# A change to a kernel

A Trainium2 kernel in Tile. Each change is traced through the code before it is run; then its result is given, and at the end why.

## The inputs

From the reference program:

~~~python
D_MODEL = 1024
BATCH = 1
SEQ = 256
DEPTH = 2
MIX_WIDTH = D_MODEL
POOL_WIDTH = MIX_WIDTH // 2
POOL_WINDOWS = (2, 4, 8, 16)
POOL_GROUPS = len(POOL_WINDOWS)
POOL_GC = POOL_WIDTH // POOL_GROUPS
N_HEADS = 4
QK_NOPE = 128
QK_ROPE = 64
V_HEAD = 128
QK_HEAD = QK_NOPE + QK_ROPE
MLA_WIDTH = N_HEADS * V_HEAD
Q_LORA = 384
KV_LORA = 256
ROPE_THETA = 10000.0
SOFTMAX_SCALE = 1.0 / math.sqrt(QK_HEAD)
Q_BLOCK = 128
IN_COLS = POOL_WIDTH + Q_LORA + KV_LORA + QK_ROPE
D_FF = 2816
N_SUBLAYERS = 3
EPS = 1e-6
DEPTH_2 = 1
D_MIX = D_MODEL
D_SSM = D_MIX // 2
D_ATTN = D_MIX - D_SSM
SSM_GROUP = 16
N_SSM_GROUPS = D_SSM // SSM_GROUP
SSM_STATE = 64
DT_MIN = 1e-3
DT_MAX = 1e-1
HEAD_DIM = 64
N_HEADS_2 = D_ATTN // HEAD_DIM
MOBA_BLOCK = 256
MOBA_TOPK = 3
Q_CHUNK = 16
D_FF_2 = -(-8 * D_MODEL // (3 * 256)) * 256
RMS_EPS = 1e-6
_first_inputs = second_inputs
_narrow_inputs = second_inputs
_drawn_inputs = setup_inputs
def setup_inputs(seed=0):
    out = dict(first_inputs(seed))
    for name, value in second_inputs(seed + 1).items():
        if name != "x":
            out[name + "_2"] = value
    return out
def setup_inputs(seed=0):
    import zlib
    import numpy as np
    out = dict(_drawn_inputs(seed))
    spreads = {}
    factors = {'q_a_norm': 3.371, 'ssm_a_re_2': 2.887}
    for name, (base, spread) in spreads.items():
        noise = np.random.default_rng([zlib.crc32(name.encode()), seed]).standard_normal(out[name].shape)
        drawn = base * np.exp(spread * noise) if base else spread * noise
        out[name] = __import__('jax').numpy.asarray(drawn.astype(out[name].dtype))
    for name, factor in factors.items():
        out[name] = (out[name] * factor).astype(out[name].dtype)
    return out
~~~

## The kernel

This version passes the check below. Parts that the changes do not touch are left out, as marked.

~~~python
import math
from contextlib import ExitStack
import numpy as np
import concourse.bass as bass
import concourse.tile as tile
from concourse import mybir
from concourse._compat import with_exitstack
F32 = mybir.dt.float32
F32R = mybir.dt.float32r
I32 = mybir.dt.int32
AF = mybir.ActivationFunctionType
ALU = mybir.AluOpType
AX = mybir.AxisListType
PSUM = bass.MemoryType.PSUM
P = 128
D = 1024
S = 256
F = 2816
NF = F // P
ND = D // P
EPS = 1e-6
NEG = -1.0e30
WCH = 2048
ROWS = {}
_n = 0
for _name, _r in (
    ("c", 8), ("ffn1_norm", 16), ("mix_norm", 16), ("ffn2_norm", 16), ("pool_scale", 8),
    ("q_a_norm", 6), ("kv_a_norm", 4), ("final_norm", 8), ("g_pre_mix_2", 8), ("b_glu_2", 4),
    ("g_ssm_out_2", 4), ("g_attn_out_2", 4), ("g_post_mix_2", 8), ("g_pre_ffn_2", 8),
    ("ssm_d_2", 4), ("ssm_a_re_2", 16), ("ssm_a_im_2", 16), ("ssm_log_dt_2", 16), ("ada_b", 144),
# ... lines 31 to 33 left out
NROWS = -(-_n // P) * P
ADA_PARTS = [(0, 1), (0, 0), (0, 2), (0, 4), (0, 3), (0, 5), (0, 7), (0, 6), (0, 8), (1, 1), (1, 0), (1, 2),
             (1, 4), (1, 3), (1, 5), (1, 7), (1, 6), (1, 8)]
C_ID, C_PERM, C_MASK, C_SEL, C_INV, C_SGN, C_CNT = 0, 128, 256, 640, 644, 645, 646
NCONST = C_CNT + 4 * 16
@with_exitstack
def kernel_body(ctx: ExitStack, tc: tile.TileContext, a: dict, out: bass.AP):
    nc = tc.nc
    dve, act, pool, pe, sp = nc.vector, nc.scalar, nc.gpsimd, nc.tensor, nc.sync
    keep = ctx.enter_context(tc.tile_pool(name="keep", bufs=1))
    wraw = ctx.enter_context(tc.tile_pool(name="wraw", bufs=4))
    whi = ctx.enter_context(tc.tile_pool(name="whi", bufs=3))
    wlo = ctx.enter_context(tc.tile_pool(name="wlo", bufs=2))
    tmp = ctx.enter_context(tc.tile_pool(name="tmp", bufs=2))
    sml = ctx.enter_context(tc.tile_pool(name="sml", bufs=2))
    pm = ctx.enter_context(tc.tile_pool(name="pm", bufs=2, space=PSUM))
    ps = ctx.enter_context(tc.tile_pool(name="ps", bufs=4, space=PSUM))
    early = ExitStack()
    wada = early.enter_context(tc.tile_pool(name="wada", bufs=1))
    def kt(shape, name, dt=F32):
        return keep.tile(shape, dt, name=name, tag=name)
    def big():
        return pm.tile([P, 2, 512], F32, name="pmt", tag="pmt")
    def bank():
        return ps.tile([P, 512], F32, name="pst", tag="pst")
    def mm(o, l, r, st, sp_):
        pe.matmul(o, l, r, start=st, stop=sp_)
    def mm3(o, wh, wl, xh, xl, st, sp_):
        mm(o, wh, xh, st, False)
        mm(o, wh, xl, False, False)
        mm(o, wl, xh, False, sp_)
    cst = kt([P, NCONST], "cst")
    sp.dma_start(cst, a["cst"])
    setup = ExitStack()
    first = setup.enter_context(tc.tile_pool(name="first", bufs=1))
    rows = first.tile([P, NROWS // P, P], F32, name="rows", tag="rows")
    sp.dma_start(rows, a["rows"].rearrange("(b p) c -> p b c", p=P))
    posi = first.tile([P, S], I32, name="posi", tag="posi", bufs=1)
# ... lines 72 to 79 left out
    for b in range(NROWS // P):
        t = bank()
        pe.transpose(t[:, :P], rows[:, b, :], ident)
        act.copy(cols[:, b * P:(b + 1) * P], t[:, :P])
    def col(name, i=0, n=None):
        r0, r = ROWS[name]
        n = r if n is None else n
        return cols[:, r0 + i:r0 + i + n]
    c_act = kt([P, 8], "c_act")
    act.activation(c_act, col("c"), AF.Silu)
    mods = [kt([P, 9, 8], f"mod{l}") for l in range(2)]
    stream = []
    def add_w(src, key):
        stream.append((key, src))
    def add_ada(i):
        for k in range(8):
            stream.append(("ada", i, k))
    ada_state = {}
    def ada_step(e):
        _, g, k = e
        raw = wraw.tile([P, WCH], F32, name="raw", tag="raw")
        sp.dma_start(raw, a["ada_w"][g, k])
        if k == 0:
            ada_state["acc"] = wada.tile([P, WCH], F32, name="adacc", tag="adacc", bufs=1)
# ... lines 104 to 108 left out
        if k < 7:
            return
        pt = bank()
        for s in range(4):
            mm(pt[32 * s:32 * s + 32, :], ones[:, :32], acc[:, s * 512:(s + 1) * 512], True, True)
        row = wada.tile([P, 512], F32, name="adrow", tag="adrow", bufs=1)
        act.copy(row, pt)
        pc = bank()
        for i in range(4):
            mm(pc[:, 4 * i:4 * i + 4], row[:, i * P:(i + 1) * P], sel4, True, True)
        for gi in range(2):
            l, p = ADA_PARTS[2 * g + gi]
# ... lines 121 to 125 left out
                in1=bb.rearrange("p (h i) -> p h i", h=2), op=ALU.add)
    ready = {}
    state = {"i": 0}
    cur = {}
    def pump_one():
        e = stream[state["i"]]
        state["i"] += 1
        if e[0] == "ada":
            ada_step(e)
            return
        key, src = e
        n = 1
        for d_ in src.shape[1:]:
            n *= d_
        raw = wraw.tile([P, WCH], F32, name="raw", tag="raw")
        sp.dma_start(raw[:, :n], src)
        h = whi.tile([P, WCH], F32R, name="whi", tag="whi")
        act.copy(h[:, :n], raw[:, :n])
        lo = wlo.tile([P, WCH], F32R, name="wlo", tag="wlo")
        dve.tensor_tensor(out=lo[:, :n], in0=raw[:, :n], in1=h[:, :n].bitcast(F32), op=ALU.subtract)
        ready[key] = (h, lo)
    AHEAD = 2
    def pump_to(key):
        idx = next(j for j in range(len(stream)) if stream[j][0] == key)
        seen = 0
        tgt = idx + 1
        while tgt < len(stream) and seen < AHEAD:
            if stream[tgt][0] != "ada":
                seen += 1
            tgt += 1
        while state["i"] < tgt:
            pump_one()
    def weight(key, **dims):
        pump_to(key)
        h, lo = ready.pop(key)
        return h, lo
    def mix(wl, al):
        na, nw = len(al), len(wl)
        j = 0
        for i, w in enumerate(wl):
            while j < na and (j * nw) <= i * na:
                stream.append(al[j])
                j += 1
            stream.append(w)
        stream.extend(al[j:])
    def collect(fn, *args):
        k = len(stream)
        fn(*args)
        r = stream[k:]
        del stream[k:]
        return r
    def ffn_gu(tag, w):
        return [((tag, "gu", f), w[f].rearrange("p g k c -> p (g k c)")) for f in range(NF)]
    def ffn_dn(tag, w):
        return [((tag, "dn", d, h), w[d, :, 11 * h:11 * h + 11].rearrange("p f c -> p (f c)"))
                for d in range(ND) for h in range(2)]
    def mix1(l):
        r = [(("m", l, "z", i), a["w_in"][l, i].rearrange("p m k c -> p (m k c)")) for i in range(3)]
        r.append((("m", l, "kv"), a["w_kv_b"][l]))
        r += [(("m", l, "z", i), a["w_in"][l, i].rearrange("p m k c -> p (m k c)")) for i in (3, 4)]
        r += [(("m", l, "q", i), a["w_q_b"][l, i].rearrange("p m k c -> p (m k c)")) for i in range(2)]
        r += [(("m", l, "o", g, i), a["w_out"][l, g, i].rearrange("p m k c -> p (m k c)"))
              for g in range(2) for i in range(2)]
        return r
# ... lines 190 to 216 left out
    mh = kt([P, ND, 258], "mh", F32R)
    ml = kt([P, ND, 258], "ml", F32R)
    pool.memset(mh[:, :, 256:258].bitcast(F32), 0.0)
    pool.memset(ml[:, :, 256:258].bitcast(F32), 0.0)
    def split(hi, lo, src, scale=None):
        if scale is None:
            act.copy(hi, src)
            dve.tensor_tensor(out=lo, in0=src, in1=hi.bitcast(F32), op=ALU.subtract)
        else:
            act.activation(hi, src, AF.Copy, scale=scale)
            dve.scalar_tensor_tensor(out=lo, in0=src, scalar=scale, in1=hi.bitcast(F32),
                                     op0=ALU.mult, op1=ALU.subtract)
    def scaled_gain(name, i, l, part):
        g = sml.tile([P, 8], F32, name="gsc", tag="gsc", bufs=3)
        dve.scalar_tensor_tensor(out=g, in0=mods[l][:, part, :], scalar=1.0, in1=col(name, i, 8),
                                 op0=ALU.add, op1=ALU.mult)
        return g
    def gate_col(l, part, f):
        g = sml.tile([P, 8], F32, name="gate", tag="gate", bufs=3)
        dve.tensor_scalar(out=g, in0=mods[l][:, part, :], scalar1=f, scalar2=None, op0=ALU.mult)
        return g
    def shift_in(l, part):
        act.copy(mh[:, :, 256:257], mods[l][:, part, :].unsqueeze(2))
        dve.tensor_tensor(out=ml[:, :, 256:257], in0=mods[l][:, part, :].unsqueeze(2),
                          in1=mh[:, :, 256:257].bitcast(F32), op=ALU.subtract)
    class SumSq:
        def __init__(self, tag="ssq"):
            self.t = tmp.tile([P, S], F32, name=tag, tag=tag, bufs=2 if tag == "ssq" else 1)
            self.first = True
        def add(self, src, scale=1.0, bias=0.0):
            if self.first:
                act.activation(self.t, src, AF.Square, scale=scale, bias=bias)
                self.first = False
            else:
                q = tmp.tile([P, S], F32, name="sq", tag="sq", bufs=2)
                act.activation(q, src, AF.Square, scale=scale, bias=bias)
                pool.tensor_tensor(out=self.t, in0=self.t, in1=q, op=ALU.add)
        def mean(self, n):
            pt = bank()
            for b in range(2):
                mm(pt[:, b:b + 1], self.t[:, b * P:(b + 1) * P], ones[:, 0:1], True, True)
            v = sml.tile([P, 2], F32, name="msq", tag="msq", bufs=4)
            dve.tensor_scalar(out=v, in0=pt[:, 0:2], scalar1=1.0 / n, scalar2=None, op0=ALU.mult)
            return v
    def rsqrt(v, n=2):
        e = sml.tile([P, n], F32, name="rs_e", tag="rs_e", bufs=4)
        dve.tensor_scalar(out=e, in0=v, scalar1=EPS, scalar2=None, op0=ALU.add)
        u = sml.tile([P, n], F32, name="rs_u", tag="rs_u", bufs=4)
        y = sml.tile([P, n], F32, name="rs_y", tag="rs_y", bufs=6)
        dve.tensor_scalar(out=u.bitcast(I32), in0=e.bitcast(I32), scalar1=1, scalar2=None,
                          op0=ALU.logical_shift_right)
        dve.tensor_scalar(out=y.bitcast(I32), in0=u.bitcast(I32), scalar1=-1.0, scalar2=float(0x5F3759DF),
                          op0=ALU.mult, op1=ALU.add)
        for _ in range(3):
            dve.tensor_tensor(out=u, in0=y, in1=y, op=ALU.mult)
            dve.scalar_tensor_tensor(out=u, in0=u, scalar=-0.5, in1=e, op0=ALU.mult, op1=ALU.mult)
            dve.scalar_tensor_tensor(out=y, in0=u, scalar=1.5, in1=y, op0=ALU.add, op1=ALU.mult)
        return y
    def spread(y):
        dg = tmp.tile([P, S], F32, name="diag", tag="diag", bufs=2)
        for b in range(2):
            dve.tensor_scalar(out=dg[:, b * P:(b + 1) * P], in0=ident, scalar1=y[:, b:b + 1],
                              scalar2=None, op0=ALU.mult)
        pt = bank()
        mm(pt[:, :S], ones, dg, True, True)
        r = tmp.tile([P, S], F32, name="rrep", tag="rrep", bufs=4)
        act.copy(r, pt[:, :S])
        return r
    def over_tokens(r):
        return r.unsqueeze(1).to_broadcast([P, 2, S])
    def ffn_up(tag, r, shifted, gh, gl):
        N = 258 if shifted else 256
        for f in range(NF):
            wh, wl = weight((tag, "gu", f))
            wh = wh.rearrange("p (g k c) -> p g k c", g=2, k=8)
            wl = wl.rearrange("p (g k c) -> p g k c", g=2, k=8)
            pt = big()
            for g in range(2):
                for k in range(8):
                    mm3(pt[:, g, :N], wh[:, g, k], wl[:, g, k], mh[:, k, :N], ml[:, k, :N], k == 0, k == 7)
            t = cur["p"].tile([P, 2, S], F32, name="t_gu", tag="t_gu", bufs=2)
            dve.tensor_tensor(out=t, in0=pt[:, :, :S], in1=over_tokens(r), op=ALU.mult)
            sg = tmp.tile([P, S], F32, name="t_s", tag="t_s", bufs=2)
            gg = cur["p"].tile([P, S], F32, name="t_g", tag="t_g", bufs=2)
            if shifted:
                bc = sml.tile([P, 2], F32, name="bc", tag="bc", bufs=3)
                dve.tensor_copy(bc.unsqueeze(2), pt[:, :, 256:257])
                act.activation(sg, t[:, 0], AF.Silu, bias=bc[:, 0:1])
                dve.scalar_tensor_tensor(out=gg, in0=t[:, 1], scalar=bc[:, 1:2], in1=sg,
                                         op0=ALU.add, op1=ALU.mult)
            else:
                act.activation(sg, t[:, 0], AF.Silu)
                dve.tensor_tensor(out=gg, in0=t[:, 1], in1=sg, op=ALU.mult)
            split(gh[:, f], gl[:, f], gg)
    def ffn_down(tag, gh, gl, after):
        for d in range(ND):
            pt = big()
            for h in range(2):
                wh, wl = weight((tag, "dn", d, h))
                for j in range(11):
                    f = 11 * h + j
                    mm3(pt[:, 0, :S], wh[:, j * P:(j + 1) * P], wl[:, j * P:(j + 1) * P],
                        gh[:, f], gl[:, f], f == 0, f == NF - 1)
            after(d, pt[:, 0, :S])
    def residual(gate, gsc, ssq):
        def after(d, pt):
            dve.scalar_tensor_tensor(out=x[:, d], in0=pt, scalar=gate[:, d:d + 1], in1=x[:, d],
                                     op0=ALU.mult, op1=ALU.add)
            ssq.add(x[:, d])
            split(mh[:, d, :S], ml[:, d, :S], x[:, d], gsc[:, d:d + 1])
        return after
    TWO_PI = 2.0 * math.pi
    PI1 = 6.28125
    PI2 = float(np.float32(np.floor((TWO_PI - PI1) * 2.0 ** 21) / 2.0 ** 21))
    PI3 = float(np.float32(TWO_PI - PI1 - PI2))
    MAGIC = 1.5 * 2.0 ** 23
    HALF = float(np.float32(math.pi / 2))
    PIF = 3.1415925
    def sincos(ang, sin_out, cos_out, shape, pool_):
# ... lines 336 to 343 left out
        dve.tensor_scalar(out=r, in0=r, scalar1=PIF, scalar2=-PIF, op0=ALU.min, op1=ALU.max)
        act.activation(sin_out, r, AF.Sin)
        dve.tensor_scalar(out=k, in0=r, scalar1=-1.0, scalar2=None, op0=ALU.mult)
        dve.tensor_tensor(out=k, in0=k, in1=r, op=ALU.max)
        dve.tensor_scalar(out=k, in0=k, scalar1=-1.0, scalar2=HALF, op0=ALU.mult, op1=ALU.add)
        act.activation(cos_out, k, AF.Sin)
    def exp_(dst, src, n, pool_):
        LN2H = 0.693359375
# ... lines 352 to 368 left out
    xin = first.tile([P, 2, D], F32, name="xin", tag="xin")
    sp.dma_start(xin, a["x"].rearrange("(b p) d -> p b d", p=P))
    for d in range(ND):
        t = bank()
        for b in range(2):
            pe.transpose(t[:, b * P:(b + 1) * P], xin[:, b, d * P:(d + 1) * P], ident)
        act.copy(x[:, d], t[:, :S])
    ssq = SumSq()
    for d in range(ND):
        ssq.add(x[:, d])
    r = spread(rsqrt(ssq.mean(D)))
    while state["i"] < 8:
        pump_one()
    gsc = scaled_gain("ffn1_norm", 0, 0, 1)
    for d in range(ND):
        split(mh[:, d, :S], ml[:, d, :S], x[:, d], gsc[:, d:d + 1])
    shift_in(0, 0)
    cosT = kt([P, S], "cosT")
    sinT = kt([P, S], "sinT")
    def tp(shape):
        return first.tile([P, S], F32, name="ang", tag="ang", bufs=3)
    def rope_tables():
        ang = tp([P, S])
        dve.tensor_copy(ang, posi)
        dve.tensor_scalar(out=ang, in0=ang, scalar1=cst[:, C_INV:C_INV + 1], scalar2=None, op0=ALU.mult)
        sincos(ang, sinT, cosT, [P, S], tp)
        dve.tensor_scalar(out=sinT, in0=sinT, scalar1=cst[:, C_SGN:C_SGN + 1], scalar2=None, op0=ALU.mult)
    LC = 64
    mag = kt([P, 16], "mag")
    w64 = kt([P, 2, 16], "w64")
    c3 = kt([P, 3, 16, 32], "c3")
    ct, st_ = kt([P, 16, LC], "ct"), kt([P, 16, LC], "st")
    def tt(o, i0, i1, op):
        dve.tensor_tensor(out=o, in0=i0, in1=i1, op=op)
    def ssm_tables():
        gp = first
        def t16(shape=None):
            return gp.tile([P, 16], F32, name="t16", tag="t16", bufs=12)
        def n16(name, bufs=1):
            return gp.tile([P, 16], F32, name=name, tag=name, bufs=bufs)
        are, aim = col("ssm_a_re_2"), col("ssm_a_im_2")
        dt_, ang, ex = n16("dt"), n16("th"), n16("ex")
        exp_(dt_, col("ssm_log_dt_2"), 16, t16)
        tt(ang, aim, dt_, ALU.mult)
        tt(ex, are, dt_, ALU.mult)
# ... lines 414 to 432 left out
        cw = gp.tile([P, 2, 16, 32], F32, name="cw", tag="cw")
        sp.dma_start(cw, a["ssm_c_2"])
        ctmp = gp.tile([P, 16, 32], F32, name="ctmp", tag="ctmp")
# ... lines 436 to 483 left out
    def softmax_rows(st, scale, tag):
        sm = cur["p"].tile([P, 384], F32, name="a_sm", tag="a_sm", bufs=2)
        mx = sml.tile([P, 2], F32, name="a_mx", tag="a_mx", bufs=3)
        su = sml.tile([P, 2], F32, name="a_su", tag="a_su", bufs=3)
# ... lines 488 to 500 left out
    def transposed(sm):
        tpz = bank()
        pe.transpose(tpz[:, 0:128], sm[:, 0:128], ident)
        pe.transpose(tpz[:, 128:256], sm[:, 128:256], ident)
        pe.transpose(tpz[:, 256:384], sm[:, 256:384], ident)
        pt = cur["p"].tile([P, 384], F32, name="a_pt", tag="a_pt", bufs=2)
        act.copy(pt, tpz[:, :384])
        return pt
    def mixer(l, r, gate, gsc, ssq_out):
        with tc.tile_pool(name=f"mx{l}", bufs=1) as mp:
            cur["p"] = mp
            def mt(shape, name, dt=F32, bufs=1):
                return mp.tile(shape, dt, name=name, tag=name, bufs=bufs)
            def ztiles(i):
# ... lines 515 to 521 left out
                bc = sml.tile([P, 2], F32, name="bc", tag="bc", bufs=3)
                dve.tensor_copy(bc.unsqueeze(2), pt[:, :, 256:257])
                t = cur["p"].tile([P, 2, S], F32, name="t_gu", tag="t_gu", bufs=2)
                dve.tensor_tensor(out=t, in0=pt[:, :, :S], in1=over_tokens(r), op=ALU.mult)
                return t, bc
            def latent(src, b, g, hi, lo, sq):
                sq.add(src, bias=b)
                f = cur["p"].tile([P, S], F32, name="lat", tag="lat", bufs=2)
                dve.tensor_scalar(out=f, in0=src, scalar1=b, scalar2=g, op0=ALU.add, op1=ALU.mult)
                split(hi, lo, f)
# ... lines 532 to 540 left out
            def rope(src, cosr, sinr, dst):
                pt = bank()
                mm(pt[:, :S], perm, src, True, True)
                t1 = cur["p"].tile([P, S], F32, name="rp1", tag="rp1", bufs=2)
                dve.tensor_tensor(out=t1, in0=pt[:, :S], in1=sinr, op=ALU.mult)
                t2 = cur["p"].tile([P, S], F32, name="rp2", tag="rp2", bufs=2)
                pool.tensor_tensor(out=t2, in0=src, in1=cosr, op=ALU.mult)
                pool.tensor_tensor(out=dst, in0=t1, in1=t2, op=ALU.add)
            t, bc = ztiles(1)
            kr = cur["p"].tile([P, S], F32, name="krf", tag="lat", bufs=2)
# ... lines 551 to 580 left out
            for i in range(2):
                t, bc = ztiles(3 + i)
                for j in range(2):
# ... lines 584 to 595 left out
                    pool.tensor_tensor(out=run[:, :16], in0=run[:, :16], in1=cst[:, c0:c0 + 16], op=ALU.mult)
                    dve.scalar_tensor_tensor(out=df[:, g], in0=run, scalar=1.0 / w, in1=u,
                                             op0=ALU.mult, op1=ALU.subtract)
            qn = mt([P, 4, S], "qn")
# ... lines 600 to 603 left out
            for i in range(2):
                wh, wl = weight(("m", l, "q", i))
                for m in range(3):
                    mq = 3 * i + m
                    pt = bank()
                    for k in range(3):
                        o = (m * 3 + k) * P
                        mm3(pt[:, :S], wh[:, o:o + P], wl[:, o:o + P], qh[:, k], ql[:, k], k == 0, k == 2)
                    if mq < 4:
                        dve.tensor_tensor(out=qn[:, mq], in0=pt[:, :S], in1=qrep, op=ALU.mult)
                    else:
                        qf = cur["p"].tile([P, S], F32, name="lat", tag="lat", bufs=2)
                        act.copy(qf, pt[:, :S])
                        rope(qf, cosq, sinq, qr[:, mq - 4])
            ph, pl = mh[:, 0:4, :S], ml[:, 0:4, :S]
            for g in range(4):
                pt = bank()
                mm(pt[:, :S], pw[:, g], df[:, g], True, True)
                split(ph[:, g], pl[:, g], pt[:, :S], col("pool_scale", 4 * l + g, 1))
            oh, ol = mt([P, 4, S], "oh", F32R), mt([P, 4, S], "ol", F32R)
            scale = 1.0 / math.sqrt(192.0)
            for h in range(4):
                st = bank()
                hp = 64 * (h % 2)
                qq, kk = qr[hp:hp + 64, h // 2], krope[hp:hp + 64]
                mm(st[:, 0:P], qn[:, h, 0:P], kn[:, h, 0:P], True, False)
                mm(st[:, 0:P], qq[:, 0:P], kk[:, 0:P], False, True)
                mm(st[:, P:384], qn[:, h, P:S], kn[:, h], True, False)
                mm(st[:, P:384], qq[:, P:S], kk, False, True)
                pt = transposed(softmax_rows(st, scale, "m"))
                po = bank()
                mm(po[:, :S], vt[:, 0, h * P:(h + 1) * P], pt[:, 0:S], True, False)
                mm(po[:, P:S], vt[:, 1, h * P:(h + 1) * P], pt[:, S:384], False, True)
                split(oh[:, h], ol[:, h], po[:, :S])
            for g, (sh_, sl_) in enumerate(((ph, pl), (oh, ol))):
                after = residual(gate, gsc, ssq_out)
                for i in range(2):
                    wh, wl = weight(("m", l, "o", g, i))
                    for m in range(4):
                        d = 4 * i + m
                        pt = bank()
                        for k in range(4):
                            o = (m * 4 + k) * P
                            mm3(pt[:, :S], wh[:, o:o + P], wl[:, o:o + P], sh_[:, k], sl_[:, k], k == 0, k == 3)
                        if g == 0:
                            dve.scalar_tensor_tensor(out=x[:, d], in0=pt[:, :S], scalar=gate[:, d:d + 1],
                                                     in1=x[:, d], op0=ALU.mult, op1=ALU.add)
                        else:
                            after(d, pt[:, :S])
    rope_tables()
    ssm_tables()
    setup.close()
    for l in range(2):
        for which in (1, 2):
            tag = f"f{which}{l}"
            with tc.tile_pool(name="g" + tag, bufs=1) as gp:
                cur["p"] = gp
                gh = gp.tile([P, NF, S], F32R, name="gh", tag="gh")
                gl = gp.tile([P, NF, S], F32R, name="gl", tag="gl")
                ffn_up(tag, r, True, gh, gl)
                last = which == 2 and l == 1
                if which == 1:
                    gate, gsc = gate_col(l, 2, 0.5), scaled_gain("mix_norm", 8 * l, l, 4)
                else:
                    gate = gate_col(l, 8, 0.5)
                    if not last:
                        gsc = scaled_gain("ffn1_norm", 8, 1, 1)
                    else:
                        gsc = sml.tile([P, 8], F32, name="gsc", tag="gsc", bufs=3)
                        dve.tensor_tensor(out=gsc, in0=col("final_norm"), in1=col("g_pre_mix_2"), op=ALU.mult)
                ssq = SumSq()
                after = residual(gate, gsc, ssq)
                if last:
                    ssf = SumSq("ssf")
                    base = after
                    def after(d, pt, base=base, ssf=ssf):
                        base(d, pt)
                        ssf.add(x[:, d], scale=col("final_norm", d, 1))
                ffn_down(tag, gh, gl, after)
            if not last:
                shift_in(l if which == 1 else 1, 3 if which == 1 else 0)
                r = spread(rsqrt(ssq.mean(D)))
            if which == 1:
                gate, gsc = gate_col(l, 5, 1.0), scaled_gain("ffn2_norm", 8 * l, l, 7)
                ssq = SumSq()
                mixer(l, r, gate, gsc, ssq)
                shift_in(l, 6)
                r = spread(rsqrt(ssq.mean(D)))
    r1 = rsqrt(ssq.mean(D))
    m2 = ssf.mean(D)
    t = sml.tile([P, 2], F32, name="r1sq", tag="r1sq", bufs=1)
    dve.tensor_tensor(out=t, in0=r1, in1=r1, op=ALU.mult)
    dve.tensor_tensor(out=t, in0=t, in1=m2, op=ALU.mult)
    rrcol = rsqrt(t)
    dve.tensor_tensor(out=rrcol, in0=rrcol, in1=r1, op=ALU.mult)
    rr = spread(rrcol)
    r1rep = spread(r1)
    early.close()
    with tc.tile_pool(name="b2", bufs=1) as mp:
        cur["p"] = mp
        def mt(shape, name, dt=F32, bufs=1):
            return mp.tile(shape, dt, name=name, tag=name, bufs=bufs)
        def ztiles2(i):
            wh, wl = weight(("b", "z", i))
            wh = wh.rearrange("p (m k c) -> p m k c", m=2, k=8)
            wl = wl.rearrange("p (m k c) -> p m k c", m=2, k=8)
            pt = big()
            for m in range(2):
                for k in range(8):
                    mm3(pt[:, m, :S], wh[:, m, k], wl[:, m, k], mh[:, k, :S], ml[:, k, :S], k == 0, k == 7)
            return pt[:, :, :S]
        u_ = mt([P, 4, S], "u")
        for i in range(2):
            dve.tensor_tensor(out=u_[:, 2 * i:2 * i + 2], in0=ztiles2(i), in1=over_tokens(rr), op=ALU.mult)
        ys = mt([P, 4, S], "ys")
        ysh, ysl = mh[:, 0:4, :S], ml[:, 0:4, :S]
        bw = mt([P, 4, 2, P], "bw")
        sp.dma_start(bw, a["ssm_b_2"])
        NCH = S // LC
        def ssm_tile(jt):
            j0 = slice(4 * jt, 4 * jt + 4)
            v = mt([P, 2, 4, NCH, LC], "v", bufs=2)
            for jj in range(4):
                j = 4 * jt + jj
                pb = bank()
                us = u_[32 * jj:32 * jj + 32, jt]
                for c in range(2):
                    pe.matmul(pb[:, c * S:(c + 1) * S], bw[32 * jj:32 * jj + 32, jt, c], us,
                              start=True, stop=True, tile_position=(32 * jj, 0))
                pb4 = pb.rearrange("p (c h s) -> p c h s", c=2, h=NCH)
                cj = ct[:, j].unsqueeze(1).unsqueeze(1).to_broadcast([P, 2, NCH, LC])
                sj = st_[:, j].unsqueeze(1).unsqueeze(1).to_broadcast([P, 2, NCH, LC])
# ... lines 736 to 742 left out
            for h in range(NCH):
                for jj in range(4):
                    for c in range(2):
                        j = 4 * jt + jj
                        dve.tensor_tensor_scan(v[:, c, jj, h], mag[:, j:j + 1].to_broadcast([P, LC]),
                                               v[:, c, jj, h], 0.0 if ini is None else ini[:, c, jj:jj + 1],
                                               ALU.mult, ALU.add)
                if h == NCH - 1:
# ... lines 751 to 755 left out
                ini = mt([P, 2, 4], "ini", bufs=2)
                tt(ini[:, 0], i1[:, 0], i2[:, 1], ALU.subtract)
                tt(ini[:, 1], i1[:, 1], i2[:, 0], ALU.add)
            po = bank()
            for jj in range(4):
                j = 4 * jt + jj
                cj = ct[:, j].unsqueeze(1).unsqueeze(1).to_broadcast([P, 2, NCH, LC])
# ... lines 763 to 768 left out
                for i, (w, o) in enumerate(((0, q1[:, 0]), (1, q2[:, 1]), (2, q2[:, 0]), (2, q1[:, 1]))):
                    pe.matmul(po[32 * jj:32 * jj + 32, :S], c3[:, w, j], o, start=i == 0, stop=i == 3,
                              tile_position=(0, 32 * jj))
            yp = mt([P, S], "lat", bufs=2)
            dve.scalar_tensor_tensor(out=yp, in0=u_[:, jt], scalar=col("ssm_d_2", jt, 1), in1=po[:, :S],
                                     op0=ALU.mult, op1=ALU.add)
            act.activation(ys[:, jt], yp, AF.Gelu_apprx_tanh)
        for jt in range(4):
            ssm_tile(jt)
        qk = mt([P, 8, S], "qk")
        for i in range(4):
            dve.tensor_tensor(out=qk[:, 2 * i:2 * i + 2], in0=ztiles2(2 + i), in1=over_tokens(rr), op=ALU.mult)
        vt = mt([P, 2, 512], "vt2")
        pv = big()
        for i in range(2):
            wh, wl = weight(("b", "v", i))
            for b in range(2):
                for kk in range(4):
                    k = 4 * i + kk
                    xh, xl = mh[:, k, b * P:(b + 1) * P], ml[:, k, b * P:(b + 1) * P]
                    o = kk * 512
                    mm(pv[:, b], xh, wh[:, o:o + 512], k == 0, False)
                    mm(pv[:, b], xl, wh[:, o:o + 512], False, False)
                    mm(pv[:, b], xh, wl[:, o:o + 512], False, k == 7)
        for b in range(2):
            act.activation(vt[:, b], pv[:, b], AF.Copy, scale=rrcol[:, b:b + 1])
        for jt in range(4):
            split(ysh[:, jt], ysl[:, jt], ys[:, jt])
        for d in range(ND):
            dve.scalar_tensor_tensor(out=x[:, d], in0=x[:, d], scalar=col("final_norm", d, 1), in1=r1rep,
                                     op0=ALU.mult, op1=ALU.mult)
        oh, ol = mt([P, 4, S], "oh2", F32R), mt([P, 4, S], "ol2", F32R)
        ssa = SumSq("ssk")
        for hp in range(4):
            po = bank()
            for i in range(2):
                h = 2 * hp + i
                rows_ = slice(64 * i, 64 * i + 64)
                q_, k_ = qk[rows_, hp], qk[rows_, 4 + hp]
                st = bank()
                mm(st[:, 0:P], q_[:, 0:P], k_[:, 0:P], True, True)
                mm(st[:, P:384], q_[:, P:S], k_, True, True)
                pt = transposed(softmax_rows(st, 0.125, "b"))
                pe.matmul(po[rows_, :S], vt[:, 0, h * 64:h * 64 + 64], pt[:, 0:S], start=True, stop=False,
                          tile_position=(0, 64 * i))
                pe.matmul(po[rows_, P:S], vt[:, 1, h * 64:h * 64 + 64], pt[:, S:384], start=False, stop=True,
                          tile_position=(0, 64 * i))
            ssa.add(po[:, :S])
            split(oh[:, hp], ol[:, hp], po[:, :S], col("g_attn_out_2", hp, 1))
        ra = spread(rsqrt(ssa.mean(512)))
        y = mt([P, 8, S], "qk")
        def out_half(g, sh_, sl_, fin):
            for i in range(2):
                wh, wl = weight(("b", "o", g, i))
                for m in range(4):
                    d = 4 * i + m
                    pt = bank()
                    for k in range(4):
                        o = (m * 4 + k) * P
                        mm3(pt[:, :S], wh[:, o:o + P], wl[:, o:o + P], sh_[:, k], sl_[:, k], k == 0, k == 3)
                    fin(d, pt[:, :S])
        out_half(1, oh, ol, lambda d, pt: dve.tensor_tensor(out=y[:, d], in0=pt, in1=ra, op=ALU.mult))
        wh, wl = weight(("b", "glu"))
        yh, yl = mh[:, 4:8, :S], ml[:, 4:8, :S]
        sss = SumSq("ssk")
        for e in range(4):
            pt = bank()
            for k in range(4):
                o = (e * 4 + k) * P
                mm3(pt[:, :S], wh[:, o:o + P], wl[:, o:o + P], ysh[:, k], ysl[:, k], k == 0, k == 3)
            sg = tmp.tile([P, S], F32, name="t_s", tag="t_s", bufs=2)
            act.activation(sg, pt[:, :S], AF.Sigmoid, bias=col("b_glu_2", e, 1))
            yo = cur["p"].tile([P, S], F32, name="lat", tag="lat", bufs=2)
            dve.tensor_tensor(out=yo, in0=ys[:, e], in1=sg, op=ALU.mult)
            sss.add(yo)
            split(yh[:, e], yl[:, e], yo, col("g_ssm_out_2", e, 1))
        rs = spread(rsqrt(sss.mean(512)))
        ssy = SumSq()
        def fin(d, pt):
            t = cur["p"].tile([P, S], F32, name="lat", tag="lat", bufs=2)
            dve.tensor_tensor(out=t, in0=pt, in1=rs, op=ALU.mult)
            dve.tensor_tensor(out=y[:, d], in0=y[:, d], in1=t, op=ALU.add)
            ssy.add(y[:, d])
        out_half(0, yh, yl, fin)
        rp = spread(rsqrt(ssy.mean(D)))
        ssq = SumSq()
        for d in range(ND):
            t = cur["p"].tile([P, S], F32, name="lat", tag="lat", bufs=2)
            dve.scalar_tensor_tensor(out=t, in0=y[:, d], scalar=col("g_post_mix_2", d, 1), in1=rp,
                                     op0=ALU.mult, op1=ALU.mult)
            dve.tensor_tensor(out=x[:, d], in0=x[:, d], in1=t, op=ALU.add)
            ssq.add(x[:, d])
            split(mh[:, d, :S], ml[:, d, :S], x[:, d], col("g_pre_ffn_2", d, 1))
        r = spread(rsqrt(ssq.mean(D)))
    with tc.tile_pool(name="gf3", bufs=1) as gp:
        cur["p"] = gp
        gh = gp.tile([P, NF, S], F32R, name="gh", tag="gh")
        gl = gp.tile([P, NF, S], F32R, name="gl", tag="gl")
        xt = gp.tile([P, 2, D], F32, name="xt", tag="xt")
        gpost = gp.tile([P, D], F32, name="gpost", tag="gpost")
        sp.dma_start(gpost, a["g_post_ffn_2"].to_broadcast([P, D]))
        ffn_up("f3", r, False, gh, gl)
        for b in range(2):
            for dg in range(2):
                t = bank()
                for i in range(4):
                    d = 4 * dg + i
                    pe.transpose(t[:, i * P:(i + 1) * P], x[:, d, b * P:(b + 1) * P], ident)
                act.copy(xt[:, b, dg * 512:(dg + 1) * 512], t)
        sq4 = sml.tile([P, 2, 2], F32, name="sq4", tag="sq4", bufs=1)
        accs = []
        for h in range(2):
            pt = big()
            accs.append(pt)
            for i in range(6):
                wh, wl = weight(("f3", "dn", h, i))
                for j in range(min(4, NF - 4 * i)):
                    f = 4 * i + j
                    for b in range(2):
                        xh, xl = gh[:, f, b * P:(b + 1) * P], gl[:, f, b * P:(b + 1) * P]
                        o = j * 512
                        mm(pt[:, b], xh, wh[:, o:o + 512], f == 0, False)
                        mm(pt[:, b], xl, wh[:, o:o + 512], False, False)
                        mm(pt[:, b], xh, wl[:, o:o + 512], False, f == NF - 1)
            for b in range(2):
                jk = gp.tile([P, 512], F32, name="jk", tag="t_gu", bufs=2)
                act.activation(jk, pt[:, b], AF.Square, accum_out=sq4[:, b, h:h + 1])
        ms = sml.tile([P, 2], F32, name="ms", tag="ms", bufs=1)
        dve.tensor_tensor(out=ms, in0=sq4[:, :, 0], in1=sq4[:, :, 1], op=ALU.add)
        dve.tensor_scalar(out=ms, in0=ms, scalar1=1.0 / D, scalar2=None, op0=ALU.mult)
        rf = rsqrt(ms)
        ov = out.rearrange("(b p) d -> p b d", p=P)
        for h in range(2):
            hs = slice(h * 512, h * 512 + 512)
            for b in range(2):
                t = gp.tile([P, 512], F32, name="fo", tag="t_gu", bufs=2)
                dve.scalar_tensor_tensor(out=t, in0=accs[h][:, b], scalar=rf[:, b:b + 1], in1=gpost[:, hs],
                                         op0=ALU.mult, op1=ALU.mult)
                dve.tensor_tensor(out=xt[:, b, hs], in0=xt[:, b, hs], in1=t, op=ALU.add)
                sp.dma_start(ov[:, b, hs], xt[:, b, hs])
def _const_table():
    t = np.zeros((P, NCONST), np.float32)
# ... lines 911 to 926 left out
def _tiles(w, order):
    K = w.shape[0]
    w = w[:, order] if order is not None else w
    M = w.shape[1]
    return w.reshape(K // P, P, M // P, P).transpose(2, 1, 0, 3)
def _pairs(t, n):
    m, p, k, c = t.shape
    return np.ascontiguousarray(t.reshape(m // n, n, p, k, c).transpose(0, 2, 1, 3, 4))
# ... lines 935 to 950 left out
    def gu(g, u):
        return np.ascontiguousarray(np.stack([_tiles(g, None), _tiles(u, None)], axis=2))
    def dn(w):
        return np.ascontiguousarray(_tiles(w, None))
# ... lines 955 to 972 left out
    def wo(w):
        t = _tiles(w, None).reshape(2, 4, P, 2, 4, P)
        return np.ascontiguousarray(t.transpose(3, 0, 2, 1, 4, 5))
# ... lines 976 to 993 left out
def kernel(**inputs):
    import concourse.bacc as _bacc
    from concourse.bass_utils import run_bass_kernel_spmd as _run
    arrays = _layout({n: np.asarray(v) for n, v in inputs.items()})
    nc = _bacc.Bacc("TRN2", target_bir_lowering=False, num_devices=1)
    aps = {n: nc.dram_tensor(f"in_{n}_dram", v.shape, mybir.dt.from_np(v.dtype), kind="ExternalInput").ap()
           for n, v in arrays.items()}
    out = nc.dram_tensor("out_0_dram", (S, D), F32, kind="ExternalOutput").ap()
    with tile.TileContext(nc) as tc:
        kernel_body(tc, aps, out)
    res = _run(nc, [{f"in_{n}_dram": v for n, v in arrays.items()}], core_ids=[0])
    return res.results[0]["out_0_dram"].reshape(1, S, D)
~~~

## The check

Each version is built for the chip and then run in the instruction-level simulator with its race detector on. The run must end, and the outputs must be finite and agree with the reference within bounds. A version can fail by a data race, a semaphore race, a deadlock, NaN or inf, wrong values, a read of memory that it has not written, or a refusal by the build. The simulator fills memory that was never written with NaN and refuses most reads of bytes that still belong to an earlier tile. Tile gives a tile its slot at its first write; tiles of one tag take their slots in the order in which the code first writes them, while other ready work may be reordered; a deadlock over slots is found when the kernel is built.

## Change 1, to the kernel above

~~~diff
--- before.py
+++ after.py
@@ -46,16 +46,19 @@
     wlo = ctx.enter_context(tc.tile_pool(name="wlo", bufs=2))
     tmp = ctx.enter_context(tc.tile_pool(name="tmp", bufs=2))
     sml = ctx.enter_context(tc.tile_pool(name="sml", bufs=2))
-    pm = ctx.enter_context(tc.tile_pool(name="pm", bufs=2, space=PSUM))
-    ps = ctx.enter_context(tc.tile_pool(name="ps", bufs=4, space=PSUM))
+    cur = {}
     early = ExitStack()
+    cur["pm"] = early.enter_context(tc.tile_pool(name="pm", bufs=2, space=PSUM))
+    cur["ps"] = early.enter_context(tc.tile_pool(name="ps", bufs=4, space=PSUM))
     wada = early.enter_context(tc.tile_pool(name="wada", bufs=1))
     def kt(shape, name, dt=F32):
         return keep.tile(shape, dt, name=name, tag=name)
     def big():
-        return pm.tile([P, 2, 512], F32, name="pmt", tag="pmt")
-    def bank():
-        return ps.tile([P, 512], F32, name="pst", tag="pst")
+        return cur["pm"].tile([P, 2, 512], F32, name="pmt", tag="pmt")
+    def bank(tag="pst", bufs=None):
+        return cur["ps"].tile([P, 512], F32, name=tag, tag=tag, bufs=bufs)
+    def two():
+        return cur["ps"].tile([P, 2, S], F32, name="two", tag="two", bufs=3)
     def mm(o, l, r, st, sp_):
         pe.matmul(o, l, r, start=st, stop=sp_)
     def mm3(o, wh, wl, xh, xl, st, sp_):
@@ -126,7 +129,6 @@
                 in1=bb.rearrange("p (h i) -> p h i", h=2), op=ALU.add)
     ready = {}
     state = {"i": 0}
-    cur = {}
     def pump_one():
         e = stream[state["i"]]
         state["i"] += 1
@@ -290,10 +292,11 @@
             wh, wl = weight((tag, "gu", f))
             wh = wh.rearrange("p (g k c) -> p g k c", g=2, k=8)
             wl = wl.rearrange("p (g k c) -> p g k c", g=2, k=8)
-            pt = big()
+            pt = big() if shifted else two()
             for g in range(2):
                 for k in range(8):
-                    mm3(pt[:, g, :N], wh[:, g, k], wl[:, g, k], mh[:, k, :N], ml[:, k, :N], k == 0, k == 7)
+                    mm3(pt[:, g, :N], wh[:, g, k], wl[:, g, k], mh[:, k, :N], ml[:, k, :N],
+                        k == 0 and (shifted or g == 0), k == 7)
             t = cur["p"].tile([P, 2, S], F32, name="t_gu", tag="t_gu", bufs=2)
             dve.tensor_tensor(out=t, in0=pt[:, :, :S], in1=over_tokens(r), op=ALU.mult)
             sg = tmp.tile([P, S], F32, name="t_s", tag="t_s", bufs=2)
@@ -373,16 +376,16 @@
         for b in range(2):
             pe.transpose(t[:, b * P:(b + 1) * P], xin[:, b, d * P:(d + 1) * P], ident)
         act.copy(x[:, d], t[:, :S])
-    ssq = SumSq()
-    for d in range(ND):
-        ssq.add(x[:, d])
-    r = spread(rsqrt(ssq.mean(D)))
-    while state["i"] < 8:
+    while state["i"] < 10:
         pump_one()
     gsc = scaled_gain("ffn1_norm", 0, 0, 1)
     for d in range(ND):
         split(mh[:, d, :S], ml[:, d, :S], x[:, d], gsc[:, d:d + 1])
     shift_in(0, 0)
+    ssq = SumSq()
+    for d in range(ND):
+        ssq.add(x[:, d])
+    r = spread(rsqrt(ssq.mean(D)))
     cosT = kt([P, S], "cosT")
     sinT = kt([P, S], "sinT")
     def tp(shape):
@@ -615,11 +618,6 @@
                         qf = cur["p"].tile([P, S], F32, name="lat", tag="lat", bufs=2)
                         act.copy(qf, pt[:, :S])
                         rope(qf, cosq, sinq, qr[:, mq - 4])
-            ph, pl = mh[:, 0:4, :S], ml[:, 0:4, :S]
-            for g in range(4):
-                pt = bank()
-                mm(pt[:, :S], pw[:, g], df[:, g], True, True)
-                split(ph[:, g], pl[:, g], pt[:, :S], col("pool_scale", 4 * l + g, 1))
             oh, ol = mt([P, 4, S], "oh", F32R), mt([P, 4, S], "ol", F32R)
             scale = 1.0 / math.sqrt(192.0)
             for h in range(4):
@@ -635,21 +633,28 @@
                 mm(po[:, :S], vt[:, 0, h * P:(h + 1) * P], pt[:, 0:S], True, False)
                 mm(po[:, P:S], vt[:, 1, h * P:(h + 1) * P], pt[:, S:384], False, True)
                 split(oh[:, h], ol[:, h], po[:, :S])
+            ph, pl = mh[:, 0:4, :S], ml[:, 0:4, :S]
+            pt = big().rearrange("p b (h s) -> p (b h) s", h=2)
+            for g in range(4):
+                mm(pt[:, g], pw[:, g], df[:, g], True, True)
+                split(ph[:, g], pl[:, g], pt[:, g], col("pool_scale", 4 * l + g, 1))
             for g, (sh_, sl_) in enumerate(((ph, pl), (oh, ol))):
                 after = residual(gate, gsc, ssq_out)
                 for i in range(2):
                     wh, wl = weight(("m", l, "o", g, i))
                     for m in range(4):
                         d = 4 * i + m
-                        pt = bank()
+                        if m % 2 == 0:
+                            pb = big()
+                        pt = pb[:, m % 2, :S]
                         for k in range(4):
                             o = (m * 4 + k) * P
-                            mm3(pt[:, :S], wh[:, o:o + P], wl[:, o:o + P], sh_[:, k], sl_[:, k], k == 0, k == 3)
+                            mm3(pt, wh[:, o:o + P], wl[:, o:o + P], sh_[:, k], sl_[:, k], k == 0, k == 3)
                         if g == 0:
-                            dve.scalar_tensor_tensor(out=x[:, d], in0=pt[:, :S], scalar=gate[:, d:d + 1],
+                            dve.scalar_tensor_tensor(out=x[:, d], in0=pt, scalar=gate[:, d:d + 1],
                                                      in1=x[:, d], op0=ALU.mult, op1=ALU.add)
                         else:
-                            after(d, pt[:, :S])
+                            after(d, pt)
     rope_tables()
     ssm_tables()
     setup.close()
@@ -699,6 +704,7 @@
     rr = spread(rrcol)
     r1rep = spread(r1)
     early.close()
+    cur["ps"] = ctx.enter_context(tc.tile_pool(name="ps2", bufs=2, space=PSUM))
     with tc.tile_pool(name="b2", bufs=1) as mp:
         cur["p"] = mp
         def mt(shape, name, dt=F32, bufs=1):
@@ -707,11 +713,11 @@
             wh, wl = weight(("b", "z", i))
             wh = wh.rearrange("p (m k c) -> p m k c", m=2, k=8)
             wl = wl.rearrange("p (m k c) -> p m k c", m=2, k=8)
-            pt = big()
+            pt = two()
             for m in range(2):
                 for k in range(8):
-                    mm3(pt[:, m, :S], wh[:, m, k], wl[:, m, k], mh[:, k, :S], ml[:, k, :S], k == 0, k == 7)
-            return pt[:, :, :S]
+                    mm3(pt[:, m], wh[:, m, k], wl[:, m, k], mh[:, k, :S], ml[:, k, :S], m == k == 0, k == 7)
+            return pt
         u_ = mt([P, 4, S], "u")
         for i in range(2):
             dve.tensor_tensor(out=u_[:, 2 * i:2 * i + 2], in0=ztiles2(i), in1=over_tokens(rr), op=ALU.mult)
@@ -725,7 +731,7 @@
             v = mt([P, 2, 4, NCH, LC], "v", bufs=2)
             for jj in range(4):
                 j = 4 * jt + jj
-                pb = bank()
+                pb = bank("pb", 2)
                 us = u_[32 * jj:32 * jj + 32, jt]
                 for c in range(2):
                     pe.matmul(pb[:, c * S:(c + 1) * S], bw[32 * jj:32 * jj + 32, jt, c], us,
@@ -756,7 +762,7 @@
                 ini = mt([P, 2, 4], "ini", bufs=2)
                 tt(ini[:, 0], i1[:, 0], i2[:, 1], ALU.subtract)
                 tt(ini[:, 1], i1[:, 1], i2[:, 0], ALU.add)
-            po = bank()
+            po = bank("po", 1)
             for jj in range(4):
                 j = 4 * jt + jj
                 cj = ct[:, j].unsqueeze(1).unsqueeze(1).to_broadcast([P, 2, NCH, LC])
@@ -779,7 +785,7 @@
         for i in range(4):
             dve.tensor_tensor(out=qk[:, 2 * i:2 * i + 2], in0=ztiles2(2 + i), in1=over_tokens(rr), op=ALU.mult)
         vt = mt([P, 2, 512], "vt2")
-        pv = big()
+        pv = [two(), two()]
         for i in range(2):
             wh, wl = weight(("b", "v", i))
             for b in range(2):
@@ -787,11 +793,11 @@
                     k = 4 * i + kk
                     xh, xl = mh[:, k, b * P:(b + 1) * P], ml[:, k, b * P:(b + 1) * P]
                     o = kk * 512
-                    mm(pv[:, b], xh, wh[:, o:o + 512], k == 0, False)
-                    mm(pv[:, b], xl, wh[:, o:o + 512], False, False)
-                    mm(pv[:, b], xh, wl[:, o:o + 512], False, k == 7)
+                    mm(pv[b].rearrange("p a b -> p (a b)"), xh, wh[:, o:o + 512], k == 0, False)
+                    mm(pv[b].rearrange("p a b -> p (a b)"), xl, wh[:, o:o + 512], False, False)
+                    mm(pv[b].rearrange("p a b -> p (a b)"), xh, wl[:, o:o + 512], False, k == 7)
         for b in range(2):
-            act.activation(vt[:, b], pv[:, b], AF.Copy, scale=rrcol[:, b:b + 1])
+            act.activation(vt[:, b], pv[b].rearrange("p a b -> p (a b)"), AF.Copy, scale=rrcol[:, b:b + 1])
         for jt in range(4):
             split(ysh[:, jt], ysl[:, jt], ys[:, jt])
         for d in range(ND):
@@ -822,22 +828,26 @@
                 wh, wl = weight(("b", "o", g, i))
                 for m in range(4):
                     d = 4 * i + m
-                    pt = bank()
+                    if m % 2 == 0:
+                        pb = two()
+                    pt = pb[:, m % 2]
                     for k in range(4):
                         o = (m * 4 + k) * P
-                        mm3(pt[:, :S], wh[:, o:o + P], wl[:, o:o + P], sh_[:, k], sl_[:, k], k == 0, k == 3)
-                    fin(d, pt[:, :S])
+                        mm3(pt, wh[:, o:o + P], wl[:, o:o + P], sh_[:, k], sl_[:, k], k == 0 and m % 2 == 0, k == 3)
+                    fin(d, pt)
         out_half(1, oh, ol, lambda d, pt: dve.tensor_tensor(out=y[:, d], in0=pt, in1=ra, op=ALU.mult))
         wh, wl = weight(("b", "glu"))
         yh, yl = mh[:, 4:8, :S], ml[:, 4:8, :S]
         sss = SumSq("ssk")
         for e in range(4):
-            pt = bank()
+            if e % 2 == 0:
+                pb = two()
+            pt = pb[:, e % 2]
             for k in range(4):
                 o = (e * 4 + k) * P
-                mm3(pt[:, :S], wh[:, o:o + P], wl[:, o:o + P], ysh[:, k], ysl[:, k], k == 0, k == 3)
+                mm3(pt, wh[:, o:o + P], wl[:, o:o + P], ysh[:, k], ysl[:, k], k == 0 and e % 2 == 0, k == 3)
             sg = tmp.tile([P, S], F32, name="t_s", tag="t_s", bufs=2)
-            act.activation(sg, pt[:, :S], AF.Sigmoid, bias=col("b_glu_2", e, 1))
+            act.activation(sg, pt, AF.Sigmoid, bias=col("b_glu_2", e, 1))
             yo = cur["p"].tile([P, S], F32, name="lat", tag="lat", bufs=2)
             dve.tensor_tensor(out=yo, in0=ys[:, e], in1=sg, op=ALU.mult)
             sss.add(yo)
@@ -878,7 +888,7 @@
         sq4 = sml.tile([P, 2, 2], F32, name="sq4", tag="sq4", bufs=1)
         accs = []
         for h in range(2):
-            pt = big()
+            pt = [two().rearrange("p a b -> p (a b)") for _ in range(2)]
             accs.append(pt)
             for i in range(6):
                 wh, wl = weight(("f3", "dn", h, i))
@@ -887,12 +897,12 @@
                     for b in range(2):
                         xh, xl = gh[:, f, b * P:(b + 1) * P], gl[:, f, b * P:(b + 1) * P]
                         o = j * 512
-                        mm(pt[:, b], xh, wh[:, o:o + 512], f == 0, False)
-                        mm(pt[:, b], xl, wh[:, o:o + 512], False, False)
-                        mm(pt[:, b], xh, wl[:, o:o + 512], False, f == NF - 1)
+                        mm(pt[b], xh, wh[:, o:o + 512], f == 0, False)
+                        mm(pt[b], xl, wh[:, o:o + 512], False, False)
+                        mm(pt[b], xh, wl[:, o:o + 512], False, f == NF - 1)
             for b in range(2):
                 jk = gp.tile([P, 512], F32, name="jk", tag="t_gu", bufs=2)
-                act.activation(jk, pt[:, b], AF.Square, accum_out=sq4[:, b, h:h + 1])
+                act.activation(jk, pt[b], AF.Square, accum_out=sq4[:, b, h:h + 1])
         ms = sml.tile([P, 2], F32, name="ms", tag="ms", bufs=1)
         dve.tensor_tensor(out=ms, in0=sq4[:, :, 0], in1=sq4[:, :, 1], op=ALU.add)
         dve.tensor_scalar(out=ms, in0=ms, scalar1=1.0 / D, scalar2=None, op0=ALU.mult)
@@ -902,7 +912,7 @@
             hs = slice(h * 512, h * 512 + 512)
             for b in range(2):
                 t = gp.tile([P, 512], F32, name="fo", tag="t_gu", bufs=2)
-                dve.scalar_tensor_tensor(out=t, in0=accs[h][:, b], scalar=rf[:, b:b + 1], in1=gpost[:, hs],
+                dve.scalar_tensor_tensor(out=t, in0=accs[h][b], scalar=rf[:, b:b + 1], in1=gpost[:, hs],
                                          op0=ALU.mult, op1=ALU.mult)
                 dve.tensor_tensor(out=xt[:, b, hs], in0=xt[:, b, hs], in1=t, op=ALU.add)
                 sp.dma_start(ov[:, b, hs], xt[:, b, hs])
~~~

### Trace

1. The diff, hunk by hunk.
- Pools: `pm` (2 × [P,2,512]) and `ps` (4 × [P,512]) move from `ctx` into `early`. `cur` is created earlier. `bank(tag, bufs)` gains arguments. `two()` is new: tag `two`, [P,2,256], `bufs=3`, from `cur["ps"]`.
- The later `cur = {}` is removed.
- `ffn_up`: the unshifted case uses `two()` and one start per bank.
- Prologue: the pump goes to 10 instead of 8, and the `ssq`/`r` block moves below `shift_in(0, 0)`.
- `mixer`: the pool projection moves after attention into one `big()`, and output pairs use `big()`.
- After `early.close()`: `ps2`, `bufs=2`, becomes `cur["ps"]`.
- Second block: `ztiles2`, `pv`, `out_half`, GLU and the final down projection use `two()`; the ssm uses tag `pb` (2) and tag `po` (1).
- Final scaling reads `accs[h][b]`.

2. PSUM space. Before `early.close()`: `pmt` 2 × 4 KiB is 4 banks, and `pst` 4 × 2 KiB is 4 banks, total 8. After it: `pst` 2, `two` 3 (2·256·4 = 2048 bytes, one bank each), `pb` 2, `po` 1, total 8. The Trainium skill's PSUM page gives 8 banks per partition, so both phases fit exactly. `early` was entered after the `ctx` pools, `setup` closes before it, and the mixer and FFN pools close inside the loop. Closing is last-in first-out.

3. Does any code call `big()` after its pool closes? The printed callers after that point are `ztiles2`, `pv`, `ffn_up("f3", r, False, ...)` and the final down loop. All four now take `two()`, so the line `pt = big() if shifted else two()` closes this. `cur` exists before `big()` is first called, and `cur["p"]` is still set by each phase.

4. Prologue. Entries 0..7 give ada group 0, if the stream starts there; the stream's composition is in left-out lines. That part is the same as before. Two extra entries are pumped early. At most they are two weights: `whi` 2 of 3 slots, `wlo` 2 of 2. The next `wlo` is written only after `weight((tag, "gu", 0))` pumps ahead, and it waits for the matmuls of the first weight, which do not need it. `pump_to` finds `state["i"]` already advanced and `ready` filled. `r` is still made before `ffn_up`. The banks of `mean` and `spread` now follow the ada banks, whose readers need nothing from `ssq`. No cycle arises.

5. Mixer pool projection. `big().rearrange("p b (h s) -> p (b h) s", h=2)` merges strides 512 and 256 into four steps of 256 floats, and `pt[:, g]` is 1 KiB. Groups 0 and 1 share a bank and each matmul has start and stop. Could the start of group 1 damage group 0? By the skill's PSUM page a start clears bits, not data, and group 0 has no later matmul, so its values stay. The copy out of group 0 beside the write of group 1 is in one tile and one bank, which Tile orders. `ph, pl` write `mh[:, 0:4]` after the `z` matmuls read it, and the g=1 `after` overwrites it only after the g=0 reads; these are tracked dependencies.

6. Mixer output pairs. m=0 uses `pb[:, 0, :S]`, m=1 uses `pb[:, 1, :S]`, and m=2 takes a new `big()`. The halves are 2048 bytes apart, so each is in its own bank, and `k == 0` starts each separately. No bits are shared.

7. Shared-bank groups in `two()`. In `ffn_up` with g=0, k=0 the start clears the whole bank's bits. g=1, k=0 has no start, meets clear bits on columns 256..511 and overwrites; its `wl` and `xl` terms then add. g=1, k=0 writes the same tile and the same bank as the starting matmul, so Tile keeps it behind it in the queue. `m == k == 0` in `ztiles2`, `k == 0 and m % 2 == 0` in `out_half`, and `e % 2 == 0` in the GLU have the same shape. No start falls in the middle of a group.

8. Attention with `pst` down to 2 slots. First writes go st0, tpz0, po, st1, tpz1. With po holding one slot, st1 takes the other. Its readers belong to `softmax_rows` (partly left out), and `transposed` then takes only `sm`. So tpz1 can follow once st1 is read. tpz1 is released by `act.copy(pt, tpz[:, :384])`, before the PV matmul into po. On the printed lines two slots suffice.

9. Ssm and `pv`. `pb` has 2 slots, each jj using one; `po` has one, released by the `yp` op of each jt. The middle lines are left out; the printed reader of `po` does not need the next `po`. `pv = [two(), two()]` holds 2 of 3 slots until `act.activation(vt[:, b], ...)`. The projections before it are each consumed at once. This closes.

10. Final down projection. `for h in range(2)` runs `pt = [two().rearrange(...) for _ in range(2)]` and `accs.append(pt)`. At h=0, accs[0][0] and accs[0][1] take two `two` slots, once the `ffn_up` tiles are released by the `t` multiply. At h=1, accs[1][0] takes the third. accs[1][1] is first written by `mm(pt[b], xh, wh[:, o:o + 512], f == 0, False)` with b=1, and needs a fourth slot, while `two` has `bufs=3`.

11. Can one of the three be released before that write? The first reads are the Square activations, but each tile is read again by `dve.scalar_tensor_tensor(out=t, in0=accs[h][b], scalar=rf[:, b:b + 1], ...)`. `rf` is `rsqrt(ms)`, and `ms` adds `sq4[:, :, 0]` and `sq4[:, :, 1]`. `sq4[:, 1, 1]` is written by the Square over accs[1][1]. So accs[1][1] waits for a slot; each held slot waits for its scaling op; that op waits for `rf`; and `rf` waits for accs[1][1].

12. Does reordering help? All three other tiles have a last reader behind `rf`, so no order of ready work frees a slot. The free `pst`, `pb` and `po` banks belong to other tags, and slots are shared within a tag. Earlier, `big()` gave two 2-bank slots, which held both accumulators of four banks in all; the new count is one short.

13. Weighing. Steps 2 to 9 leave no failure on the printed lines; the bank sharing in step 7 is the riskiest of those and holds by the whole-bank clear. The cycle in steps 10 to 12 is certain on every schedule and involves only printed lines. A deadlock over slots is found when the kernel is built, so it is met before any simulated value. The forecast is a deadlock on tag `two`, at the fourth accumulator of the last down projection.

Verdict before the run: it deadlocks (chance of passing: 3 in 100).

### Result

The version deadlocked.

~~~text
DeadlockException: Deadlock detected!
Tile two_14885 (needed by I-14895, InstMatmult from kernel.py::63) is waiting for a slot of tag 'two' (without tag= or offset=, a tile's tag is its name) of pool 'ps2' (bufs=3); all of that tag's slots are held by two_14710, two_14711, two_14884.
Tile wlo_14890 (needed by I-14891, InstTensorTensor from kernel.py::147) is waiting for a slot of tag 'wlo' (without tag= or offset=, a tile's tag is its name) of pool 'wlo' (bufs=2); all of that tag's slots are held by wlo_14836, wlo_14866.
Tile whi_14918 (needed by I-14919, InstTensorCopy from kernel.py::145) is waiting for a slot of tag 'whi' (without tag= or offset=, a tile's tag is its name) of pool 'whi' (bufs=3); all of that tag's slots are held by whi_14834, whi_14864, whi_14888.
If the tiles on a line above must be live at the same time, raise bufs= for their tag or give some of them another tag.
  line 1012, in kernel: with tile.TileContext(nc) as tc:
~~~

## Trying a fix

Steps 10 to 12 found it: `two_14885` is accs[1][1], and `two_14710`, `two_14711`, `two_14884` are the three accumulators holding tag `two` (bufs=3). The `wlo` and `whi` waits follow from it. A repair must supply a fourth bank; tag `pb` has two idle.

~~~diff
--- before.py
+++ after.py
@@ -889,5 +889,5 @@
         accs = []
         for h in range(2):
-            pt = [two().rearrange("p a b -> p (a b)") for _ in range(2)]
+            pt = [bank("pb", 2)[:, :] if h else two().rearrange("p a b -> p (a b)") for _ in range(2)]
             accs.append(pt)
             for i in range(6):
~~~

The accumulators of h=0 keep two of the three `two` slots, and those of h=1 take both `pb` slots, last used in the ssm phase, so no accumulator waits for `rf`. The shape [P,512] and bufs=2 match the earlier `pb` tiles, so PSUM stays at eight banks. The main risk is a wrong value from the shared-bank groups, which this deadlock would have hidden; their starts look right, so a pass is likely. Chance of passing: 88 in 100.

The patched version stopped with an error in the simulator.

~~~text
RuntimeError: I-11669: start=False matmul into two_11644 outside an open accumulation group in that PSUM bank (none started, already stopped, or the data belongs to another group): missing start=True?
~~~

### A second try, on top of the first

The first fault is gone: the build finished, and the simulator met an error it had hidden. I-11669 is a start=False matmul into `two_11644`, refused because no group is open there. The numbers fit the first block of `ztiles2`, likely the first call: 8 values of k times 3 matmuls make 24, I-11645 to I-11668, so I-11669 is m=1, k=0. There `m == k == 0` is false, while m=0 already passed stop at `k == 7`. Step 7 looked at the bits and missed that stop. `ffn_up`, `out_half` and the GLU have the same slip. Each half gets its own start here. That clears bits only, after the other half is complete, as the `st` halves in `mixer` do. Moving the stop instead would leave groups open while `fin` reads.

~~~diff
--- before.py
+++ after.py
@@ -297,5 +297,5 @@
                 for k in range(8):
                     mm3(pt[:, g, :N], wh[:, g, k], wl[:, g, k], mh[:, k, :N], ml[:, k, :N],
-                        k == 0 and (shifted or g == 0), k == 7)
+                        k == 0, k == 7)
             t = cur["p"].tile([P, 2, S], F32, name="t_gu", tag="t_gu", bufs=2)
             dve.tensor_tensor(out=t, in0=pt[:, :, :S], in1=over_tokens(r), op=ALU.mult)
@@ -717,5 +717,5 @@
             for m in range(2):
                 for k in range(8):
-                    mm3(pt[:, m], wh[:, m, k], wl[:, m, k], mh[:, k, :S], ml[:, k, :S], m == k == 0, k == 7)
+                    mm3(pt[:, m], wh[:, m, k], wl[:, m, k], mh[:, k, :S], ml[:, k, :S], k == 0, k == 7)
             return pt
         u_ = mt([P, 4, S], "u")
@@ -834,5 +834,5 @@
                     for k in range(4):
                         o = (m * 4 + k) * P
-                        mm3(pt, wh[:, o:o + P], wl[:, o:o + P], sh_[:, k], sl_[:, k], k == 0 and m % 2 == 0, k == 3)
+                        mm3(pt, wh[:, o:o + P], wl[:, o:o + P], sh_[:, k], sl_[:, k], k == 0, k == 3)
                     fin(d, pt)
         out_half(1, oh, ol, lambda d, pt: dve.tensor_tensor(out=y[:, d], in0=pt, in1=ra, op=ALU.mult))
@@ -846,5 +846,5 @@
             for k in range(4):
                 o = (e * 4 + k) * P
-                mm3(pt, wh[:, o:o + P], wl[:, o:o + P], ysh[:, k], ysl[:, k], k == 0 and e % 2 == 0, k == 3)
+                mm3(pt, wh[:, o:o + P], wl[:, o:o + P], ysh[:, k], ysl[:, k], k == 0, k == 3)
             sg = tmp.tile([P, S], F32, name="t_s", tag="t_s", bufs=2)
             act.activation(sg, pt, AF.Sigmoid, bias=col("b_glu_2", e, 1))
~~~

Every half in a `two()` bank now opens and closes its own group, and the second opens after the first has stopped, so its whole-bank clear costs no partial sum. Slots and space are unchanged. The new risk is a second start placed before the first half's stop, but the `st` halves in `mixer` already rely on that order. Later phases have not yet run under the simulator, yet the last accumulators have full banks, so a pass is likely. Chance of passing: 86 in 100.

The patched version passed the check.

The run bears out both causes: four accumulators now have slots, and each half in a `two()` bank opens its own group. The first patch removes the deadlock. The start edits of the second only quiet the check: by the account given below, a chip would hold the same values with or without them. The first try said that a repair must supply a fourth bank, which was too strong: copying an accumulator to SBUF and scaling it from there would also free a slot, though that was not tried. It gives up the change's single start per shared bank but keeps the sharing. The four start edits were tested only together; that each was needed is not shown, nor that moving the stop would fail. The patched version was not run on a chip.

## Why change 1 failed

Tiles of one tag share its `bufs` slots, as the message says. Before the change, `pt = big()` took two slots of two banks each from `pm`, enough for all four accumulators.

The second fault has its own rule, as the simulator's message puts it for this kernel's matmuls: a matmul with start=False is refused in a bank where no group is open, and here the first half's stop had closed the group. Before the change `ztiles2` and `ffn_up` gave each half its own bank and start through `big()`, and `out_half` and the GLU took a `bank()` for each output, so no start was missing.

The Trainium skill's PSUM page says that the last-matmul flag has no observable effect on hardware, and that a matmul without the start overwrites where the bits are clear. By that account the second halves would overwrite correctly on a chip, so this refusal is the simulator's. A second start clears bits, not data, so a half that is already complete keeps its values.

On a chip. The build stops while the instructions are being ordered, so no program exists and nothing reaches a chip.

The trace in hindsight. The forecast of a deadlock was right, and steps 10 to 12 decided it. Step 13 called the bank sharing of step 7 the riskiest of the rest and held it safe by the whole-bank clear. That argument fits the bits, but the check also follows open groups, and the first half's stop had closed the only one. Step 7 did not weigh that stop, so the claim in step 13 that steps 2 to 9 leave no failure on the printed lines was wrong for the check, and the deadlock hid it. Steps 4, 8 and 9 rested partly on left-out lines; the patched version keeps their tag counts and passes, which agrees with them.

To carry over. When accumulators move to a smaller tag, count the tiles that stay live until a statistic over all of them is ready, and compare that count with the tag's `bufs`. Where two groups come to share a bank, check also, for the simulator and with matmuls called as in this kernel, that each matmul without a start falls inside a group that no stop has closed.
